# A change to a kernel

A Trainium2 kernel in Tile. Each change is traced through the code before it is run; then its result is given, and at the end why.

## The inputs

From the reference program:

~~~python
D_MODEL = 1024
BATCH = 1
SEQ = 512
DEPTH = 1
GLA_HEADS = 4
GLA_DK = 128
GLA_DV = 256
GLA_GATE_RANK = 16
GLA_TAU = 16.0
GLA_CHUNK = 64
NSA_HEADS = 8
NSA_GROUPS = 2
NSA_REP = NSA_HEADS // NSA_GROUPS
NSA_DH = 64
NSA_CMP_LEN = 32
NSA_CMP_STRIDE = 16
NSA_SLC_LEN = 64
NSA_N_SEL = 16
NSA_WINDOW = 512
NSA_Q_BLOCK = 128
D_FF = 2816
RMS_EPS = 1e-6
NEG = -1e30
GLA_QK_W = GLA_HEADS * GLA_DK
GLA_V_W = GLA_HEADS * GLA_DV
NSA_Q_W = NSA_HEADS * NSA_DH
NSA_KV_W = NSA_GROUPS * NSA_DH
NSA_GATE_W = NSA_HEADS * 3
IN_SPLITS = (GLA_QK_W, GLA_QK_W, GLA_V_W, GLA_V_W, GLA_GATE_RANK,
             NSA_Q_W, NSA_KV_W, NSA_KV_W, NSA_KV_W, NSA_KV_W, NSA_KV_W, NSA_KV_W,
             NSA_GATE_W, D_MODEL, D_MODEL)
IN_WIDTH = 4 * GLA_QK_W // 2 + 2 * GLA_V_W + GLA_GATE_RANK + NSA_Q_W + 6 * NSA_KV_W + NSA_GATE_W + 2 * D_MODEL
kernel_name = 'gla_nsa_hybrid_block'
_drawn_inputs = setup_inputs
def setup_inputs(seed: int = 0) -> dict:
    key = jax.random.key(seed)
    ks = jax.random.split(key, 24)
    f32 = jnp.float32
    def normal(k, shape, fan_in):
        return jax.random.normal(k, shape, f32) * (fan_in ** -0.5)
    def gain(k, shape):
        return 1.0 + 0.1 * jax.random.normal(k, shape, f32)
    Ld = DEPTH
    return {
        'x': jax.random.normal(ks[0], (BATCH, SEQ, D_MODEL), f32),
        'norm_mix_pre': gain(ks[1], (Ld, D_MODEL)),
        'norm_mix_post': gain(ks[2], (Ld, D_MODEL)),
        'norm_ffn_pre': gain(ks[3], (Ld, D_MODEL)),
        'norm_ffn_post': gain(ks[4], (Ld, D_MODEL)),
        'w_in': normal(ks[5], (Ld, D_MODEL, IN_WIDTH), D_MODEL),
        'gla_w_alpha2': normal(ks[6], (Ld, GLA_GATE_RANK, GLA_QK_W), GLA_GATE_RANK),
        'gla_b_alpha': 0.1 * jax.random.normal(ks[7], (Ld, GLA_QK_W), f32),
        'gla_norm_g': gain(ks[8], (Ld, GLA_DV)),
        'nsa_cmp_pe_k': 0.1 * jax.random.normal(ks[9], (Ld, NSA_CMP_LEN, NSA_DH), f32),
        'nsa_cmp_w1_k': normal(ks[10], (Ld, NSA_CMP_LEN * NSA_DH, NSA_DH), NSA_CMP_LEN * NSA_DH),
        'nsa_cmp_w2_k': normal(ks[11], (Ld, NSA_DH, NSA_DH), NSA_DH),
        'nsa_cmp_pe_v': 0.1 * jax.random.normal(ks[12], (Ld, NSA_CMP_LEN, NSA_DH), f32),
        'nsa_cmp_w1_v': normal(ks[13], (Ld, NSA_CMP_LEN * NSA_DH, NSA_DH), NSA_CMP_LEN * NSA_DH),
        'nsa_cmp_w2_v': normal(ks[14], (Ld, NSA_DH, NSA_DH), NSA_DH),
        'w_proj_gla': normal(ks[15], (Ld, GLA_V_W, D_MODEL), GLA_V_W),
        'w_proj_nsa': normal(ks[16], (Ld, NSA_Q_W, D_MODEL), NSA_Q_W),
        'w_out': normal(ks[17], (Ld, D_MODEL, D_MODEL), D_MODEL),
        'w_ffn_gate': normal(ks[18], (Ld, D_MODEL, D_FF), D_MODEL),
        'w_ffn_up': normal(ks[19], (Ld, D_MODEL, D_FF), D_MODEL),
        'w_ffn_down': normal(ks[20], (Ld, D_FF, D_MODEL), D_FF),
    }
def setup_inputs(seed=0):
    import zlib
    import numpy as np
    out = dict(_drawn_inputs(seed))
    spreads = {}
    factors = {'nsa_cmp_pe_k': 8.0}
    for name, (base, spread) in spreads.items():
        noise = np.random.default_rng([zlib.crc32(name.encode()), seed]).standard_normal(out[name].shape)
        drawn = base * np.exp(spread * noise) if base else spread * noise
        out[name] = jnp.asarray(drawn.astype(out[name].dtype))
    for name, factor in factors.items():
        out[name] = (out[name] * factor).astype(out[name].dtype)
    return out
~~~

## The kernel

This version passes the check below. Parts that the changes do not touch are left out, as marked.

~~~python
from contextlib import ExitStack, nullcontext
import concourse.bass as bass
import concourse.tile as tile
from concourse import mybir
from concourse._compat import with_exitstack
from concourse.masks import make_identity
F32 = mybir.dt.float32
F32R = mybir.dt.float32r
U8 = mybir.dt.uint8
AF = mybir.ActivationFunctionType
OP = mybir.AluOpType
AX = mybir.AxisListType
# ... lines 13 to 16 left out
NT = S // 128
# ... lines 18 to 29 left out
class Stream:
# ... lines 31 to 36 left out
    def fetch(self, raw, aps):
        at = 0
        for ap in aps:
            n = ap.shape[-1]
            if len(ap.shape) == 3:
                self.nc.sync.dma_start(raw.rearrange("p (k n) -> p k n", k=2)[:, :, at:at + n], ap)
            else:
                self.nc.sync.dma_start(raw[:, at:at + n], ap)
            at += n
    def ahead_to(self, n):
        while self.made < min(n, len(self.src)):
            i = self.made
            key, aps, cols = self.src[i]
            raw = self.pool.tile([128, 1024], F32, tag="wraw", bufs=3, name="wraw")
# ... lines 51 to 56 left out
                hi = self.pool.tile([128, 1024], F32R, tag="whi", bufs=2, name="whi")
                lo = self.pool.tile([128, 1024], F32R, tag="wlo", bufs=2, name="wlo")
            if cut < cols:
                for p, copy in zip(parts, (self.nc.vector.tensor_copy, self.nc.scalar.copy)):
                    copy(hi[:, p], raw[:, p])
                    self.nc.vector.tensor_tensor(out=lo[:, p], in0=raw[:, p], in1=hi[:, p].bitcast(F32),
                                                 op=OP.subtract)
# ... lines 64 to 67 left out
            if key in self.on_dma:
                self.nc.scalar.activation(out=lo[:, :cols], in_=raw[:, :cols], func=AF.Copy, scale=-1.0)
                self.nc.gpsimd.dma_start(lo[:, :cols], raw[:, :cols], accum_op=OP.add)
            else:
                self.nc.vector.tensor_tensor(out=lo[:, :cols], in0=raw[:, :cols], in1=hi[:, :cols].bitcast(F32),
                                             op=OP.subtract)
# ... lines 74 to 93 left out
def hybrid_block_kernel(ctx: ExitStack, tc: tile.TileContext, I, outT):
    nc = tc.nc
    act, dve, pool, pe = nc.scalar, nc.vector, nc.gpsimd, nc.tensor
    base = ctx.enter_context(tc.tile_pool(name="base", bufs=1, reuse_waits="tile"))
    wts = ctx.enter_context(tc.tile_pool(name="wts", bufs=1, side="right"))
    psum = ctx.enter_context(tc.tile_pool(name="psum", bufs=1, space=PSUM))
    def bank(tag):
        return psum.tile([128, 512], F32, tag=tag, bufs=2, name="ps_" + tag)
# ... lines 102 to 127 left out
    rs_x = base.tile([128, NT], F32, name="rs_x")
    tk = Stream(nc, wts, 1)
    for c in range(4):
        tk.plan(("tok", 0, c), I["w_tok"][0, :, c * 2 * TG:(c + 1) * 2 * TG], 2 * TG)
# ... lines 132 to 135 left out
    for c in range(4):
        tk.plan(("tok", 2, c), columns(c, (1, 0, 72), (2, 144, TG)), 2 * TC)
    tk.halved[("tok", 0, 0)] = TG
# ... lines 139 to 147 left out
    for key in with_gla + with_cmp + with_att + late:
# ... lines 149 to 151 left out
        elif kind == "pa":
            st.plan(key, I["w_proj"][n, :, 0:1024], 1024)
        elif kind == "pb":
# ... lines 155 to 165 left out
    def prod(ps, w, xh, xl, k0, kn, ktot, t=ALL):
# ... lines 167 to 180 left out
        ps = bank("mm")
        prod(ps, st.next(("h", n)), hh, hl, 0, KD, KD)
        return ps
    def split(hi, lo, src):
        act.copy(hi, src)
        dve.tensor_tensor(out=lo, in0=src, in1=hi.bitcast(F32), op=OP.subtract)
    def token_sums(acc, tag, blocks=range(NT)):
        ps = bank(tag)
# ... lines 189 to 193 left out
    def rsqrt_mean(out, ps, n, eps):
        with tc.high_priority():
            dve.tensor_scalar(out=out, in0=ps, scalar1=1.0 / n, scalar2=eps, op0=OP.mult, op1=OP.add)
            return pool.tensor_tensor(out=out, in0=out, in1=mhalf[:, 0:out.shape[1]], op=OP.pow)
    def over_partitions(rs, tag, blocks=range(NT), after=None):
        ps = bank(tag)
        with tc.issue_after(after.ins) if after else nullcontext():
# ... lines 201 to 207 left out
    for k in range(KD):
# ... lines 209 to 211 left out
        last = act.activation(out=hT[:, k, :], in_=X[:, k], func=AF.Copy, scale=g_pre[:, k:k + 1])
        dve.scalar_tensor_tensor(out=hTl[:, k, :], in0=X[:, k], scalar=g_pre[:, k:k + 1],
                                 in1=hT[:, k, :].bitcast(F32), op0=OP.mult, op1=OP.subtract)
    p_mid = tc.tile_pool(name="mid", bufs=1, reuse_waits="tile")
    mid = p_mid.__enter__()
# ... lines 217 to 244 left out
    def squares(ks, after):
        for k in ks:
            sq = acc_x if k == 0 else sqs[k % 4]
            with tc.issue_after(after.ins):
# ... lines 249 to 253 left out
    def tok_chunk(w, pss, width, c, blocks=range(NT)):
        wh, wl = w
        for i in blocks:
            t = slice(i * 128, (i + 1) * 128)
            for kk in range(2):
                k = 2 * c + kk
                cols = slice(kk * width, (kk + 1) * width)
                o = pss[i][:, 0:width]
                pe.matmul(o, hT[:, k, t], wh[:, cols], start=(k == 0), stop=False)
# ... lines 263 to 269 stand in the diff
    def in_dst(n):
        if n >= T_R:
            return rr[n - T_R]
        if n >= T_KV:
            b = "sw"[n - T_KV - 2]
            kst[b] = mid.tile([128, S], F32, tag="kst" + b, name="kst" + b)
            return kst[b]
        if n >= T_NQ:
# ... lines 278 to 281 left out
    graw, uraw, wf, queued = {}, {}, {}, {}
# ... lines 283 to 285 left out
            raw = urw[j % 2] if own else wts.tile([128, 1024], F32, tag="wraw", bufs=3, name="wraw")
            nc.sync.dma_start(raw, I["w_t"][pairs[j][i]])
            (graw, uraw)[i][j] = raw
    def minus_high(hi, lo, raw, src):
        act.copy(hi, raw)
        for a in range(0, raw.shape[-1], 512):
            c = slice(a, a + 512)
            act.activation(out=lo[:, c], in_=raw[:, c], func=AF.Copy, scale=-1.0)
            last = pool.dma_start(lo[:, c], src[:, c], accum_op=OP.add)
        return last
    def in_raw_forms(j, first=True, second=True):
        if first:
            hi, lo = slot_of(j, "a")
# ... lines 299 to 304 left out
        queued["pool"] = minus_high(hi, lo, uraw[j][:, 512:1024], I["w_t"][pairs[j][1], :, 512:1024])
        wf[j, "a22"] = (hi, lo)
    def in_sums(j):
# ... lines 308 to 310 left out
        dve.tensor_tensor(out=a[:, hi], in0=a[:, lo], in1=g[:, lo], op=OP.subtract)
        dve.tensor_tensor(out=u[:, lo], in0=g[:, lo], in1=u[:, lo], op=OP.subtract)
        dve.tensor_tensor(out=u[:, hi], in0=g[:, hi], in1=a[:, hi], op=OP.subtract)
    def slot_of(j, what):
        n = 3 * j + (1 if what == "a" else 0 if what == "s1" else 2)
        return slots[n % 5]
    def in_sum_forms(j, names):
        hi, lo = slot_of(j, names[0])
        src = uraw[j] if names[0] == "s3" else ssum[0]
        queued["cast"] = act.copy(hi, src)
        dve.tensor_tensor(out=lo, in0=src, in1=hi.bitcast(F32), op=OP.subtract)
# ... lines 322 to 324 left out
    h0, h1 = halves
    def x_of(name, q, low):
        if name in TF:
            return tform[name][low][:, q, :]
        k = q + (0 if name == "b11" else 4)
        return (hTl if low else hT)[:, k, h1 if name == "b22" else h0]
# ... lines 331 to 334 left out
    def in_unit(j):
        d1, d2 = [in_dst(n) for n in pairs[j]]
        r1, r2, rb, ra = [bank(tag)[:, 0:256] for tag in in_banks(j) for _ in range(2)]
        us = us2[0]
        def product(o, a, b, first):
            wh, wl = wf.pop((j, a))
            for q in range(4):
                c = slice(q * 128, (q + 1) * 128)
                for i, (w, low) in enumerate(((wh, False), (wh, True), (wl, False))):
                    pe.matmul(o, w[:, c], x_of(b, q, low), start=(first and q == 0 and i == 0),
                              stop=(q == 3 and i == 2), skip_group_check=True)
        def add(out, ps, b):
            return dve.tensor_tensor(out=out, in0=ps, in1=b, op=OP.add)
        product(r1, "a11", "b11", True)
        queued["us"] = act.copy(us[:, 0, :], r1)
        product(r2, "s2", "t2", True)
        add(us[:, 0, :], r2, us[:, 0, :])
        product(rb, "s3", "t3", True)
# ... lines 353 to 365 stand in the diff
            if T_NQ <= n < T_KV or n < T_GK:
                queued["dve"] = dve.scalar_tensor_tensor(out=t, in0=t, scalar=0.125 if n >= T_NQ else QSCALE, in1=rb_x,
                                                         op0=OP.mult, op1=OP.mult)
            else:
                queued["dve"] = dve.tensor_tensor(out=t, in0=t, in1=rb_x, op=OP.mult)
    def silu_r(ts):
        with tc.issue_after(gst["act"].ins), tc.issue_after(queued["us"].ins):
            for t in ts:
                gst["act"] = act.activation(out=t, in_=t, func=AF.Silu)
    lams = {}
    gst = {}
    def place(tag, shape, dt):
        return mid.tile(shape, dt, tag=tag, name="g_" + tag)
    def gates_low(tag):
# ... lines 380 to 387 stand in the diff
        dve.tensor_copy(w3[64:80, :], w_a2)
        dve.tensor_tensor(out=w3[32:48, :], in0=w_a2, in1=w3[0:16, :].bitcast(F32), op=OP.subtract)
        ps = bank(tag)
        for i in range(NT):
            pe.transpose(ps[0:16, i * 128:(i + 1) * 128], tokb[:, i, C_A:C_A + 16], ident)
# ... lines 393 to 399 stand in the diff
    def gates_in(hs, tag):
        for h in hs:
            ps = bank(tag)
            pe.matmul(ps, gst["w"][:, h * 128:(h + 1) * 128], gst["a"], start=True, stop=True)
            gst["act"] = act.activation(out=lams[h], in_=ps, func=AF.Abs, bias=b_alpha[:, h:h + 1])
            low = us2[1] if h == 3 else place(("qst2", "qst3", "ksts")[h], [128, S], F32)
            dve.tensor_scalar(out=low, in0=ps, scalar1=b_alpha[:, h:h + 1], scalar2=0.0, op0=OP.add, op1=OP.min)
            gst["low"].append(low)
    def gates_logs(f, **kw):
        with tc.issue_after(gst["act"].ins), tc.issue_after(queued["us"].ins):
# ... lines 410 to 420 stand in the diff
        if c == 1:
            squares(range(2, KD), tk.cast)
        if c == 2:
            in_load(0, (0,))
        if c < 3:
            tok_chunk(w, pss, TG, c)
        else:
            tok_chunk(w, pss, TG, c, range(0, 2))
            ps = token_sums([acc_x], "acc")
            rs_made = rsqrt_mean(rs_x, ps[:, 0:NT], D, EPS)
            tok_chunk(w, pss, TG, c, range(2, NT))
    x_rb = act.copy(rb_x, over_partitions(rs_x, "acc"))
    for i in range(NT):
        scaled(tok01[:, i, 0:TG], pss[i][:, 0:TG], i)
    t1, t2, t4 = [x.rearrange("p (k t) -> p k t", t=256) for x in (*ssum, urw[1])]
    b11, b12, b21, b22 = [X[:, k:k + 4, t] for k in (0, 4) for t in halves]
    slots = [None, sform0]
    def raw_sums():
        for k in range(KD):
            dve.tensor_scalar(out=X[:, k], in0=X[:, k], scalar1=g_pre[:, k:k + 1], scalar2=None, op0=OP.mult)
        dve.tensor_tensor(out=t1, in0=b12, in1=b11, op=OP.subtract)
        dve.tensor_tensor(out=t2, in0=b22, in1=t1, op=OP.subtract)
        dve.tensor_tensor(out=t4, in0=b21, in1=t2, op=OP.subtract)
        in_load(0, (1,))
        with tc.issue_after(x_rb.ins), tc.issue_after(rs_made.ins):
            in_raw_forms(0, second=False)
    def first_splits():
        t_split("t2", t2)
        t_split("t1", t1)
        dve.tensor_tensor(out=b12, in0=b22, in1=b12, op=OP.subtract)
        t_split("t3", b12)
    us2 = []
    def forms_room():
# ... lines 454 to 457 left out
        us2.append(s2.tile([128, 2, 256], F32, name="us"))
        us2.append(s2.tile([128, S], F32, name="low"))
        slots[0] = a
        slots.append(b)
        slots.extend([wts.tile([128, 1024], F32R, tag="w" + x, bufs=2, name="w" + x) for x in ("hi", "lo")]
                     for _ in range(2))
        return p
    def first_pair():
        t_split("t4", t4)
        in_load(1)
        with tc.issue_after(x_rb.ins), tc.issue_after(rs_made.ins):
# ... lines 469 to 472 left out
    for c in range(4):
        tok_chunk(tk.next(("tok", 2, c)), pss, TC, c)
        if c == 0:
            raw_sums()
        elif c == 1:
            first_splits()
            p_s2 = forms_room()
        elif c == 2:
            first_pair()
    with tc.issue_after(x_rb.ins), tc.issue_after(rs_made.ins):
        in_raw_forms(1, second=False)
    for i in range(NT):
        scaled(tok01[:, i, TG:512], pss[i][:, 0:72], i)
        scaled(tokb[:, i, :], pss[i][:, 72:TC], i)
    in_sum_forms(0, ("s3", "s4"))
    for j in range(NP):
        if j + 2 < NP:
            in_load(j + 2)
        in_unit(j)
        if j == NP - 1:
            with tc.issue_after(queued["us"].ins), tc.issue_after(queued["s3"].ins):
                st.ahead_to(1)
        after = queued["dve"]
        with tc.issue_after(after.ins), tc.issue_after(queued["pool"].ins):
            if j == 3:
                gates_low("tp")
            elif j == 4:
                gates_in((0, 1), "mm")
            elif j == 5:
                gates_in((2, 3), "tp")
        if j + 1 < NP:
            with tc.issue_after(queued["us"].ins):
                in_raw_forms(j + 1, first=False)
            with tc.issue_after(queued["s3"].ins):
                in_sums(j + 1)
            in_sum_forms(j + 1, ("s1", "s2"))
            in_sum_forms(j + 1, ("s3", "s4"))
        if j + 2 < NP:
            with tc.issue_after(queued["cast"].ins):
                in_raw_forms(j + 2, second=False)
        if j == 5:
            gates_logs(AF.Exp, scale=-1.0)
        elif j == 6:
# ... lines 516 to 522 stand in the diff
        warmed = act.activation(out=warm, in_=mhalf[:, 0:1], func=AF.Exp)
    def early(tag):
        return s1.tile([128, 1024], F32, tag=tag, name="e_" + tag)
    def cols(t, a, *dims):
        n = 1
        for d in dims:
            n *= d
        v = t[:, a:a + n]
        return v if len(dims) == 1 else v.rearrange("p (a b) -> p a b", b=dims[-1]) if len(dims) == 2 else \
            v.rearrange("p (a b c) -> p a b c", b=dims[1], c=dims[2])
    def gla_factors(h):
        lam = lams[h]
# ... lines 535 to 539 left out
        dve.tensor_tensor(out=dd, in0=last.to_broadcast([128, 8, 64]), in1=bb, op=OP.subtract)
        act.activation(out=e1, in_=lam, func=AF.Exp, scale=T)
        b2 = lam.rearrange("p (n two t) -> p n two t", two=2, t=64)
        d2 = dd.rearrange("p (n two) t -> p n two t", two=2)
        act.activation(out=e2[:, :, 0, :], in_=d2[:, :, 0, :], func=AF.Exp, scale=-T)
        act.activation(out=e2[:, :, 1, :], in_=b2[:, :, 1, :], func=AF.Exp, scale=-T)
        act.activation(out=dd, in_=dd, func=AF.Exp, scale=T)
        act.activation(out=el, in_=last.rearrange("p c o -> p (c o)"), func=AF.Exp, scale=T)
        el2 = el.rearrange("p (n two) -> p n two", two=2)
        dve.tensor_tensor(out=dec, in0=el2[:, :, 0], in1=el2[:, :, 1], op=OP.mult)
# ... lines 550 to 552 left out
        for s in (1, 0):
            dve.tensor_tensor(out=q4[:, :, 3 * s, :], in0=par(gq[h], s), in1=par(e1, s), op=OP.mult)
        dve.tensor_tensor(out=q4[:, :, 2, :], in0=par(gq[h], 0), in1=e2[:, :, 0, :], op=OP.mult)
        dve.tensor_tensor(out=kx[:, :, 1, :], in0=par(gk[h], 1), in1=e2[:, :, 1, :], op=OP.mult)
        pool.tensor_tensor(out=kx[:, :, 0, :], in0=par(gk[h], 0), in1=par(ddf, 0), op=OP.mult)
        pool.tensor_tensor(out=ku[:, :, 1, :], in0=par(gk[h], 1), in1=par(ddf, 1), op=OP.mult)
        pool.tensor_tensor(out=ku[:, :, 0, :], in0=kx[:, :, 0, :],
                           in1=el2[:, :, 1:2].to_broadcast([128, NT, 64]), op=OP.mult)
        pool.tensor_tensor(out=q4[:, :, 1, :], in0=q4[:, :, 3, :],
                           in1=el2[:, :, 0:1].to_broadcast([128, NT, 64]), op=OP.mult)
        gst[h] = [q4, kx, ku, dec]
    ea, eb, ec, ed = [early(tag) for tag in ("urw0", "urw1", "ssum", "uu0")]
    e1, e2 = cols(ea, 0, S), cols(ea, S, NT, 2, 64)
    dd2, q42 = [cols(eb, 0, 8, 64)], [cols(ec, 0, NT, 4, 64)]
    ku2, kx2 = [cols(eb, S, NT, 2, 64)], [cols(ed, 0, NT, 2, 64)]
    ats = [cols(ed, S, NT, 128)]
    pool.memset(ats[0], 0.0)
    pool.dma_start(ec[:, 0:128], I["triu"])
    with tc.issue_after(queued["s1"].ins):
# ... lines 572 to 577 stand in the diff
    al = p_al.__enter__().tile([128, 8, S], F32R, name="gla_lo")
    p_gt = tc.tile_pool(name="glat", bufs=1, reuse_waits="tile")
    gt = p_gt.__enter__()
    def value(h, n):
        return (tok01 if h < 2 else tok23)[:, n, (h % 2) * 256:(h % 2) * 256 + 256]
    dd2.append(gt.tile([128, 8, 64], F32, name="dd1"))
    q42.append(gt.tile([128, NT, 4, 64], F32, name="gq41"))
    for x, name in ((kx2, "gkx1"), (ku2, "gku1")):
        x.append(gt.tile([128, NT, 2, 64], F32, name=name))
# ... lines 587 to 593 stand in the diff
        at = ats[h % 2]
        ps = bank("tp")
        for n in range(NT):
            pe.matmul(ps[:, n * 128:(n + 1) * 128], kx[:, n].rearrange("p s t -> p (s t)"),
                      q4[:, n, 2:4, :].rearrange("p s t -> p (s t)"), start=True, stop=True)
        p4 = ps.rearrange("p (n c) -> p n c", c=128)
        queued["at"] = dve.copy_predicated(out=at, mask=triu8.unsqueeze(1).to_broadcast([128, NT, 128]), data=p4)
    def gla_turn(h):
        ku = gst[h][2]
        ps = bank("tp")
# ... lines 604 to 607 left out
        gst[h].append(kut)
    def gla_state(h):
        q4, kx, ku, dec, kut = gst[h]
# ... lines 611 to 613 left out
        for n, ps in enumerate(pss):
            pe.matmul(ps, kut[:, n, :], value(h, n), start=True, stop=True)
        for n, ps in enumerate(pss):
            if n == 0:
                act.copy(ss[:, 0, :], ps)
            else:
                dve.scalar_tensor_tensor(out=ss[:, n, :], in0=ss[:, n - 1, :], scalar=dec[:, n:n + 1],
                                         in1=ps, op0=OP.mult, op1=OP.add)
        gst[h].append(ss)
    def gla_out(h):
        q4, kx, ku, dec, kut, ss = gst[h]
        at = ats[h % 2]
        ps = [bank("sc"), bank("sc")]
        ssq = gt.tile([128, NT], F32, tag="gssq", bufs=2, name="gssq")
        o = gt.tile([128, NT, 256], F32, tag="go", bufs=1, name="go")
        for n in range(NT):
            out = ps[n // 2][:, (n % 2) * 256:(n % 2) * 256 + 256]
            pe.matmul(out, at[:, n, :], value(h, n), start=True, stop=(n == 0))
# ... lines 632 to 638 left out
        for n in range(NT):
            out = ps[n // 2][:, (n % 2) * 256:(n % 2) * 256 + 256]
            queued["o"] = act.activation(out=o[:, n, :], in_=out, func=AF.Copy, scale=rs[:, n:n + 1])
        gst[h] = o
    def gla_end(h):
        o = gst.pop(h)
        for f in range(2):
# ... lines 646 to 650 left out
            dve.scalar_tensor_tensor(out=sr, in0=ps, scalar=g_gla[:, f:f + 1], in1=rr[n], op0=OP.mult, op1=OP.mult)
            ah[n] = mid.tile([128, S], F32R, tag="r%d" % n, name="gla_hi%d" % n)
            split(ah[n], al[:, n, :], sr)
    def merge_gate(n, t, ps=None):
        if ps is None:
            ps = dense_h(n)
        dve.tensor_tensor(out=t, in0=ps, in1=rb_x, op=OP.mult)
        act.activation(out=t, in_=t, func=AF.Tanh, scale=0.5)
# ... lines 659 to 680 left out
    def run(key, ps=None):
        kind, n = key
        if kind == "pa":
# ... lines 684 to 686 left out
            dve.scalar_tensor_tensor(out=ta[n], in0=ta[n], scalar=1.0, in1=ps, op0=OP.add, op1=OP.mult)
        elif n >= T_MB:
            where = mid2 if n < T_MB + 4 else mixp if n < T_MB + 7 else mix2
            tb[n - T_MB] = merge_gate(n, where.tile([128, S], F32, name="tb%d" % (n - T_MB)), ps)
        elif n >= T_MA:
# ... lines 692 to 696 left out
    with tc.issue_after(warmed.ins):
        gla_factors(1)
    tok23 = gt.tile([128, NT, 512], F32, name="tok23")
    psb = []
    def values_step(c, i):
        if (c, i) == (0, 0):
            psb.extend(bank(t) for t in ("acc", "acc", "mm", "mm"))
        if i == 0:
# ... lines 705 to 718 stand in the diff
    for i, f in enumerate(fill):
        f()
        for g in when.pop(i, ()):
            g()
    for i in sorted(when):
        for g in when[i]:
            g()
    p_gt.__exit__(None, None, None)
# ... lines 727 to 738 left out
    act.activation(out=gates, in_=tokb[:, :, C_GATE:C_GATE + 24], func=AF.Tanh, scale=0.5)
    dve.tensor_scalar(out=gates, in0=gates, scalar1=0.5, scalar2=0.5, op0=OP.mult, op1=OP.add)
# ... lines 741 to 763 left out
    def compress_in(n):
        b = n - T_KV
        tmp = cin.tile([128, S], F32, tag="ctmp", bufs=1, name="ctmp")
        dve.tensor_tensor(out=tmp, in0=dense_h(n), in1=rb_x, op=OP.mult)
# ... lines 768 to 777 left out
    def compress():
        ps = bank("sc")
# ... lines 780 to 789 left out
        dve.tensor_scalar(out=bias[:, 1:2], in0=bias[:, 0:1], scalar1=0.5, scalar2=None, op0=OP.mult)
        for b in range(2):
            x = ps[kv[b], b * 65:b * 65 + 64]
            act.activation(out=th[kv[b], :], in_=x, func=AF.Tanh, scale=0.5, bias=bias[kv[b], 1:2])
            dve.tensor_scalar(out=z[kv[b], :], in0=x, scalar1=bias[kv[b], 0:1], scalar2=None, op0=OP.add)
        dve.scalar_tensor_tensor(out=hid.rearrange("p g n -> p (g n)"), in0=th, scalar=1.0, in1=z,
                                 op0=OP.add, op1=OP.mult)
# ... lines 797 to 799 left out
    def compress_out():
        hid = hids[0].rearrange("p g n -> p (g n)")
        ps = bank("sc")
        pe.matmul(ps[:, 0:64], cw2[0:64, :], hid[0:64, :], start=True, stop=True)
        for g in range(2):
            for r in range(2):
                act.activation(out=kdg[r * 64:(r + 1) * 64, g, r * 32:(r + 1) * 32],
                               in_=ps[r * 64:(r + 1) * 64, g * 32:(g + 1) * 32], func=AF.Copy, scale=0.5)
        ps = bank("sc")
        pe.matmul(ps[0:64, 0:64], hid[64:128, :], cw2[64:128, 0:64], start=True, stop=True)
        vs = cin.tile([32, 2, 64], F32, name="cvs")
        for g in range(2):
            dve.tensor_scalar(out=vs[:, g, :], in0=ps[g * 32:(g + 1) * 32, 0:64], scalar1=0.5, scalar2=None,
                              op0=OP.mult)
        for r in range(2):
            act.copy(vc3[r * 32:(r + 1) * 32, :, 0:64], vs)
        dve.tensor_tensor(out=vc3[64:96, :, 0:64], in0=vs, in1=vc3[0:32, :, 0:64].bitcast(F32), op=OP.subtract)
# ... lines 817 to 830 left out
    def cmp_softmax():
# ... lines 832 to 835 left out
        dve.tensor_tensor(out=f, in0=f, in1=m.unsqueeze(2).to_broadcast([128, 32, 32]), op=OP.subtract)
        act.activation(out=f, in_=f, func=AF.Exp)
        for i in range(NT):
            dve.tensor_tensor(out=pcs[:, i], in0=pcs[:, i],
                              in1=cmp_mask[:, i:i + 1, :].to_broadcast([128, HN, 32]), op=OP.mult)
# ... lines 841 to 843 left out
        dve.tensor_tensor(out=cz, in0=cz, in1=gate_cols(0), op=OP.mult)
        dve.tensor_tensor(out=f, in0=f, in1=z.unsqueeze(2).to_broadcast([128, 32, 32]), op=OP.mult)
# ... lines 846 to 858 left out
    def group_keys(g, b):
# ... lines 860 to 862 left out
        dve.tensor_tensor(out=kb[b][0:64, :], in0=kst[b][a, :], in1=ka[b][a, :].bitcast(F32), op=OP.subtract)
    def group_values(g, b):
# ... lines 865 to 867 left out
        dve.tensor_tensor(out=vv[b][:, :, 64:128], in0=v, in1=vv[b][:, :, 0:64].bitcast(F32), op=OP.subtract)
    heads = {}
    def head_setup(h):
# ... lines 871 to 876 left out
        dve.tensor_tensor(out=q1[o, :], in0=q[a, :], in1=q1[a, :].bitcast(F32), op=OP.subtract)
        act.copy(q3[0:64, :], q[a, :])
        dve.tensor_scalar(out=q3[64:66, :], in0=augq[64:66, :], scalar1=2.0 ** -(h + 1), scalar2=None,
                           op0=OP.mult)
# ... lines 881 to 884 left out
    def scores(h, b):
# ... lines 886 to 890 left out
        def part(blks, last):
# ... lines 892 to 901 left out
            for i in blks:
# ... lines 903 to 905 left out
                dve.tensor_tensor_reduce(out=o, in0=s, in1=causal[:, S - n:S], scale=-1.0, scalar=-NEG,
                                         op0=OP.add, op1=OP.min, accum_out=mx[:, i:i + 1])
                act.activation(out=o, in_=o, func=AF.Exp, scale=-1.0, bias=mx[:, i:i + 1],
                               accum_out=z[:, i:i + 1])
                col += n
            if last:
                dve.reciprocal(z, z)
                dve.tensor_tensor(out=z, in0=z, in1=gates[:, :, 3 * h + (1 if b == "s" else 2)], op=OP.mult)
                for i in range(NT):
                    n = 128 * (i + 1)
                    o = p[:, OFF[i]:OFF[i] + n]
                    dve.tensor_scalar(out=o, in0=o, scalar1=z[:, i:i + 1], scalar2=None, op0=OP.mult)
# ... lines 918 to 920 left out
    def head_compressed(h):
# ... lines 922 to 927 left out
        dve.tensor_tensor(out=c3[32:64, :], in0=pc[g][r, :], in1=ch[r, :].bitcast(F32), op=OP.subtract)
        c3s[h] = c3
    def head_start(h):
        ps = bank("acc")
# ... lines 932 to 935 left out
        ps = accs[h]
# ... lines 937 to 948 left out
        def add(k):
            ph, pl = parts.pop(k)
            r = slice(k * 128, S)
            end = b == "w" and k == NT - 1
            if not end:
                pe.matmul(ps[:, r], vv[b][:, k, :], ph[:, r], start=False, stop=False)
            pe.matmul(ps[0:64, r], vv[b][:, k, 0:64], pl[:, r], start=False, stop=False)
            if end:
                pe.matmul(ps[:, r], vv[b][:, k, :], ph[:, r], start=False, stop=True)
        return turn, add
    def head_end(h):
        j, e = h // 2, slice((h % 2) * 64, (h % 2) * 64 + 64)
        ps = accs.pop(h)
# ... lines 962 to 968 left out
        dve.tensor_tensor(out=bl[j][e, :], in0=t[e, :], in1=bh[j][e, :].bitcast(F32), op=OP.subtract)
# ... lines 970 to 984 left out
    def attention(fill):
        head_compressed(0)
        for i, (h, b) in enumerate(order_u):
# ... lines 988 to 990 left out
            elif h + 2 < HN:
# ... lines 992 to 1032 left out
    for n in range(8):
        ps = bank("sc")
        prod(ps, st.next(("pb", n)), lambda k: bh[k], lambda k: bl[k], 0, 4, 4)
        dve.scalar_tensor_tensor(out=tb[n], in0=tb[n], scalar=1.0, in1=ps, op0=OP.add, op1=OP.mult)
# ... lines 1037 to 1044 left out
    ffn = ctx.enter_context(tc.tile_pool(name="ffn", bufs=1, reuse_waits="tile"))
# ... lines 1046 to 1058 left out
    def w_slot(which):
        if which == "w":
            return (wts.tile([128, 1024], F32R, tag="whi", bufs=2, name="whi"),
                    wts.tile([128, 1024], F32R, tag="wlo", bufs=2, name="wlo"))
        tags = {"d0": ("d0h", "d0l"), "d1": ("d1h", "d1l"), "c": ("hl2", "hl3"), "u": ("uu", "uu"), "g3": ("g3h", "g3l"), "rw": ("rw", "rw")}[which]
        return tuple(wtile(t) for t in tags)
    for key, which in ((("o", 3), "rw"), (("o", 4), "u"), (("o", 5), "d0"), (("o", 6), "d1"),
                       (("g", 1), "g3"), (("u", 1), "u"), (("g", 2), "d1")):
# ... lines 1067 to 1079 left out
    def evac(ps, n, dst, g, t=ALL):
        act.activation(out=dst[n][:, t], in_=ps[:, t], func=AF.Copy, scale=g[:, n:n + 1])
    for n in range(3):
        ps = bank("mm")
# ... lines 1084 to 1088 left out
    sqh = {7: flat(ffn.tile([128, 2, 256], F32, tag="us", bufs=2, name="sqh7"))}
# ... lines 1090 to 1103 left out
        ps = token_sums([acc, sqh[7]], "tp", blocks[e])
        rsqrt_mean(rs1[:, 2 * e:2 * e + 2], ps[:, 2 * e:2 * e + 2], D, 4.0 * EPS)
    def resid(e, after=None):
        t = halves[e]
        rb = over_partitions(rs1, "tp", blocks[e], after)
        for k in range(KD):
# ... lines 1110 to 1112 left out
            dve.tensor_tensor(out=y, in0=y, in1=rb[:, t], op=OP.mult)
            dve.tensor_tensor(out=y, in0=y, in1=xs[i][:, j, t], op=OP.add)
            last = act.activation(out=hi, in_=y, func=AF.Copy, scale=g_fpre[:, k:k + 1])
            end = dve.scalar_tensor_tensor(out=lo, in0=y, scalar=g_fpre[:, k:k + 1], in1=hi.bitcast(F32),
                                           op0=OP.mult, op1=OP.subtract)
# ... lines 1118 to 1128 left out
        ps = token_sums([sq2[0]], "tp", blocks[e])
        return rsqrt_mean(rs2[:, r], ps[:, r], D, EPS)
    def norm2_scale(e, after):
        ps = over_partitions(rs2, "tp", blocks[e], after)
        return act.copy(rb_x[:, halves[e]], ps[:, halves[e]])
    def ffn_half(e, w, ps, ks=range(KD)):
# ... lines 1135 to 1160 left out
    def plain_out(n, pg, pu):
        a = ffn.tile([128, S], F32, tag="sl", bufs=2, name="fa")
        u = ffn.tile([128, 3, 256], F32, tag="wk", bufs=2, name="fu")[:, 0:2, :].rearrange("p a t -> p (a t)")
        dve.tensor_tensor(out=a, in0=pg, in1=rb_x, op=OP.mult)
        act.activation(out=a, in_=a, func=AF.Silu)
        dve.tensor_tensor(out=u, in0=pu, in1=rb_x, op=OP.mult)
        fr[n] = fraw(n)
        dve.tensor_tensor(out=fr[n], in0=a, in1=u, op=OP.mult)
    N0 = NPLAIN
    raws, forms = {}, {}
    SLOTS = ("d0", "d1", "c")
# ... lines 1172 to 1178 left out
            raw = wts.tile([128, 1024], F32, tag="wraw", bufs=3, name="wraw")
# ... lines 1180 to 1184 left out
    def dma_split(n, hi, lo, raw, src):
        with tc.issue_after(rb_made.ins) if n > N0 else nullcontext():
            act.copy(hi, raw)
        with tc.issue_after(rb_made.ins) if n > N0 else nullcontext():
            act.activation(out=lo, in_=raw, func=AF.Copy, scale=-1.0)
        with tc.issue_after(scale_made.ins):
# ... lines 1191 to 1200 left out
    def split_pair(n, t, names, after=None, on_dma=False, lo_after=None):
        hi, lo = next_slot()
        with tc.issue_after(after.ins) if after else nullcontext():
            act.copy(hi, t)
            if on_dma:
                act.activation(out=lo, in_=t, func=AF.Copy, scale=-1.0)
        if on_dma:
            pool.dma_start(lo, t, accum_op=OP.add)
        else:
            with tc.issue_after(lo_after.ins) if lo_after else nullcontext():
                dve.tensor_tensor(out=lo, in0=t, in1=hi.bitcast(F32), op=OP.subtract)
# ... lines 1212 to 1214 left out
    def sums_s(g, u, after=None):
        t = flat(ffn.tile([128, 2, S], F32, tag="sa", bufs=2, name="s12"))
        with tc.issue_after(after.ins) if after else nullcontext():
            dve.tensor_tensor(out=t[:, 0:512], in0=u[:, 0:512], in1=u[:, 512:1024], op=OP.add)
        dve.tensor_tensor(out=t[:, 512:1024], in0=t[:, 0:512], in1=g[:, 0:512], op=OP.subtract)
        return t
    def sums_t(g, u, s12):
        t = flat(ffn.tile([128, 2, S], F32, tag="sa", bufs=2, name="s34"))
        dve.tensor_tensor(out=t[:, 0:512], in0=g[:, 0:512], in1=u[:, 0:512], op=OP.subtract)
        dve.tensor_tensor(out=t[:, 512:1024], in0=g[:, 512:1024], in1=s12[:, 512:1024], op=OP.subtract)
        return t
    def prep_st(n, after=None):
# ... lines 1227 to 1229 left out
        split_pair(n, sums_t(g, u, s12), ("s3", "s4"))
    XF = {}
    def normed(e):
        for k in range(KD):
            dve.scalar_tensor_tensor(out=nb[k // 4][e][:, k % 4, :], in0=x1[k][:, halves[e]], scalar=g_fpre[:, k:k + 1],
                                     in1=rb_x[:, halves[e]], op0=OP.mult, op1=OP.mult)
    def x_form(name, segs, after=None):
        his, los = [], []
        for src, hi, lo in segs:
            with tc.issue_after(after.ins) if after else nullcontext():
                on_act = act.copy(hi, src)
            last = dve.tensor_tensor(out=lo, in0=src, in1=hi.bitcast(F32), op=OP.subtract)
# ... lines 1242 to 1246 left out
    def at(i):
        return flat(hT[:, 2 * i:2 * i + 2, :]), flat(hTl[:, 2 * i:2 * i + 2, :])
    def x_forms():
        seg = (slice(0, 512), slice(512, 1024))
        dve.tensor_tensor(out=b11, in0=b12, in1=b11, op=OP.subtract)
        t2 = flat(ffn.tile([128, 2, S], F32, tag="sa", bufs=2, name="t2"))
        dve.tensor_tensor(out=t2, in0=b22, in1=b11, op=OP.subtract)
        x_form("t2", [(t2, *at(1))])
        dve.tensor_tensor(out=b12, in0=b22, in1=b12, op=OP.subtract)
        hi_made, lo_made = x_form("t3", [(b12, *at(2))])
        split_pair(N0, s34, ("s3", "s4"), hi_made, False, lo_made)
        x_form("t1", [(b11, *at(3))], hi_made)
        def rest():
            dve.tensor_tensor(out=b21, in0=b21, in1=t2, op=OP.subtract)
# ... lines 1261 to 1264 left out
    def unit(n, between=None):
        tag = ("mm", "acc", "tp", "sc")[(n - N0 + 2) % 4]
        p1, p2 = bank(tag), bank(tag)
        r1, rb, r2, ra = p1[:, 0:256], p1[:, 256:512], p2[:, 0:256], p2[:, 256:512]
# ... lines 1269 to 1275 left out
        def add(out, ps, b):
            dve.tensor_tensor(out=out, in0=ps, in1=b, op=OP.add)
        us = ffn.tile([128, 2, 256], F32, tag="us", bufs=2, name="us")
# ... lines 1279 to 1281 left out
        def half_out(e, g):
            t = halves[e]
            act.activation(out=sl[:, t], in_=g, func=AF.Silu)
            dve.tensor_tensor(out=fr[n][:, t], in0=sl[:, t], in1=wk[:, 1 + e, :], op=OP.mult)
        product(r1, "a11", "b11", True)
        act.copy(us[:, 0, :], r1)
        product(r2, "s2", "t2", True)
        add(us[:, 0, :], r2, us[:, 0, :])
        product(rb, "s3", "t3", False)
        add(us[:, 1, :], rb, us[:, 0, :])
        end = between() if between else None
        product(ra, "s1", "t1", False)
        add(wk[:, 2, :], ra, us[:, 1, :])
# ... lines 1295 to 1297 left out
        add(wk[:, 1, :], rb, us[:, 0, :])
        product(ra, "s4", "b22", False)
        add(wk[:, 0, :], ra, us[:, 0, :])
# ... lines 1301 to 1305 left out
    h0, h1 = halves[1], halves[0]
# ... lines 1307 to 1313 left out
    def half_of(parts, i):
        cols = [x if len(x.shape) == 2 else flat(x) for x in parts]
        at = [(x, c) for x in cols for c in range(0, x.shape[1], 512)]
        x, c = at[i]
        return x[:, c:c + 512].rearrange("p (a t) -> p a t", t=256)[:, 0:min(2, KH - 2 * i), :]
    def dform(name, room_for, src, t):
        cols = [x if len(x.shape) == 2 else flat(x) for x in room_for]
        at = [x[:, c:c + 512] for x in cols for c in range(0, x.shape[1], 512)]
        parts = ([], [])
        for i in range(4):
            m = min(2, KH - 2 * i)
            hi, lo = [at[4 * j + i].rearrange("p (a t) -> p a t", t=256)[:, 0:m, :] for j in range(2)]
# ... lines 1326 to 1330 left out
    def down_t3(i):
        dve.tensor_tensor(out=left(i, h1), in0=right(i, h1), in1=left(i, h1), op=OP.subtract)
# ... lines 1333 to 1370 left out
    x_form("b11", [(b11, *at(0))])
# ... lines 1372 to 1412 left out
    with tc.issue_after(made["last"].ins):
# ... lines 1414 to 1420 left out
    for i in range(4):
        dve.tensor_tensor(out=half_of(t2d, i), in0=left(i, h1), in1=left(i, h0), op=OP.add)
# ... lines 1423 to 1428 left out
    def sub_t2(of, t, by):
        for i in range(4):
            dve.tensor_tensor(out=of(i, t), in0=by(i, t if by is of else h1), in1=half_of(t2d, i), op=OP.subtract)
    side = [
# ... lines 1433 to 1435 left out
        lambda: dform("t3", [quad(x, F32R, "dt3" + x) for x in ("d0h", "d0l", "e0", "e1")], left, h1),
# ... lines 1437 to 1446 left out
        raw = (wts.tile([128, 1024], F32, tag="wraw", bufs=3, name="wraw") if tag == "wraw"
               else flat(quad(tag, F32, "raw" + q)))
# ... lines 1449 to 1451 left out
    def dsum(u, name):
        r11, r12, r21, r22 = [draw[u, q] for q in ("11", "12", "21", "22")]
        if name == "s2":
            dve.tensor_tensor(out=r21, in0=r11, in1=r21, op=OP.subtract)
            x = flat(quad("a2", F32, "raws2"))[:, :KW]
            dve.tensor_tensor(out=x, in0=r22, in1=r21, op=OP.subtract)
            draw[u, "s3"], draw[u, "s2"] = r21, x
        elif name == "s1":
            dve.tensor_tensor(out=r11, in0=r11, in1=draw[u, "s2"], op=OP.add)
            draw[u, "s1"] = r11
        elif name == "s4":
            x = draw[u, "s2"]
            dve.tensor_tensor(out=x, in0=r12, in1=x, op=OP.subtract)
            draw[u, "s4"] = x
    USE = [("a11", "b11"), ("s2", "t2"), ("s3", "t3"), ("s1", "t1"), ("a22", "t4"), ("s4", "b22"), ("a12", "b21")]
# ... lines 1467 to 1469 left out
    after_form = {"s3": "21", "s1": "11", "a12": "12", "a22": "22"}
# ... lines 1471 to 1483 left out
        ps = bank("acc" if n % 2 == 0 else "tp")
# ... lines 1485 to 1494 left out
    def last_forms(i):
        if i == 0:
            dform("t4", [flat(x[:, 2 * i:2 * i + 2, :]) for i in range(2) for x in (hT, hTl)], right, h0)
        elif i == 9:
            for q in ("21", "11", "12", "22"):
                dload(3, q)
        elif i == 1:
            dform("b22", [flat(x[:, 2 * i:2 * i + 2, :]) for i in (2, 3) for x in (hT, hTl)], right, h1)
# ... lines 1503 to 1505 left out
    def add(out, a, b):
        return dve.tensor_tensor(out=out, in0=a, in1=b, op=OP.add)
    def pool_add(y, b):
        pool.tensor_tensor(out=y, in0=y, in1=b, op=OP.add)
    def down_product(j):
        u, a, b = seq[j]
        if a == "a11":
            tag = ("sc", "mm", "acc", "sc")[u]
            ps_of[u] = bank(tag), bank(tag)
            us_of[u] = ffn.tile([128, 2, 256], F32, tag="us", bufs=2, name="us")
        p1, p2 = ps_of[u]
        r1, rb, r2, ra = p1[:, 0:256], p1[:, 256:512], p2[:, 0:256], p2[:, 256:512]
        u2, u3 = us_of[u][:, 0, :], us_of[u][:, 1, :]
        ya, yb = y2[2 * u], y2[2 * u + 1]
        o, first = {"a11": (r1, True), "s2": (r2, True), "s3": (rb, False), "s1": (ra, False), "a12": (r1, False),
                    "a22": (rb, False), "s4": (ra, False)}[a]
# ... lines 1522 to 1529 left out
        elif a == "s2":
            add(u2, r2, u2)
            pool_add(yb[:, h0], u2)
            pool_add(ya[:, h1], u2)
        elif a == "s3":
            add(u3, rb, u2)
            pool_add(yb[:, h1], u3)
        else:
            y = {"s1": yb[:, h1], "a12": ya[:, h0], "a22": yb[:, h0], "s4": ya[:, h1]}[a]
# ... lines 1539 to 1552 left out
        ps = token_sums([acc, sq67[0][:, 1, :], sq67[0][:, 0, :]], "tp", blocks[e])
        rsqrt_mean(rs3[:, 2 * e:2 * e + 2], ps[:, 2 * e:2 * e + 2], D, EPS)
    def tail_out(e, rb, ks=range(KD), after=None):
        t = halves[e]
        for k in ks:
            with tc.issue_after(after.ins) if after else nullcontext():
                dve.scalar_tensor_tensor(out=y2[k][:, t], in0=y2[k][:, t], scalar=g_fpost[:, k:k + 1], in1=rb[:, t],
                                         op0=OP.mult, op1=OP.mult)
# ... lines 1561 to 1563 left out
    for j, (u, a, b) in enumerate(seq):
# ... lines 1565 to 1570 left out
        if u == 2 and a in ("s1", "s4", "a22", "a12"):
            down_square(5 if a in ("s1", "a22") else 4, h1 if a[0] == "s" else h0)
# ... lines 1573 to 1577 left out
        if u == 3 and a in ("s1", "s4", "a22", "a12"):
            tail_square(7 if a in ("s1", "a22") else 6, h1 if a[0] == "s" else h0)
        if (u, a) == (3, "s4"):
# ... lines 1581 to 1648 left out
    I = {n[3:]: nc.dram_tensor(n, v.shape, _mybir.dt.from_np(v.dtype), kind="ExternalInput").ap()
         for n, v in arrays.items()}
# ... lines 1651 to 1656 left out
~~~

## The check

Each version is built for the chip and then run in the instruction-level simulator with its race detector on. The run must end, and the outputs must be finite and agree with the reference within bounds. A version can fail by a data race, a semaphore race, a deadlock, NaN or inf, wrong values, a read of memory that it has not written, or a refusal by the build. The simulator fills memory that was never written with NaN and refuses most reads of bytes that still belong to an earlier tile. Tile gives a tile its slot at its first write; tiles of one tag take their slots in the order in which the code first writes them, while other ready work may be reordered; a deadlock over slots is found when the kernel is built.

## Change 1, to the kernel above

~~~diff
--- before.py
+++ after.py
@@ -263,7 +263,7 @@
                 pe.matmul(o, hTl[:, k, t], wh[:, cols], start=False, stop=False)
                 pe.matmul(o, hT[:, k, t], wl[:, cols], start=False, stop=(k == KD - 1))
     def scaled(out, ps, i):
-        act.activation(out=out, in_=ps, func=AF.Copy, scale=rs_x[:, i:i + 1])
+        return act.activation(out=out, in_=ps, func=AF.Copy, scale=rs_x[:, i:i + 1])
     pairs = [(T_GK + h, T_GQ + h) for h in range(HG)] + [(T_R + n, T_R + n + 1) for n in (0, 2, 4, 6)]
     pairs += [(T_NQ, T_NQ + 1), (T_NQ + 2, T_NQ + 3), (T_KV + 2, T_KV + 3)]
     NP = len(pairs)
@@ -353,13 +353,13 @@
         queued["s3"] = add(us[:, 1, :], rb, us[:, 0, :])
         if j == NP - 1:
             with tc.issue_after(queued["s3"].ins):
-                gates_sums((3,))
+                gates_minus(3)
         product(ra, "s1", "t1", True)
         queued["s1"] = add(d2[:, h1], ra, us[:, 1, :])
         product(rb, "a22", "t4", False)
         add(d2[:, h0], rb, us[:, 0, :])
         product(ra, "s4", "b22", False)
-        add(d1[:, h1], ra, us[:, 0, :])
+        queued["s4"] = add(d1[:, h1], ra, us[:, 0, :])
         product(r1, "a12", "b21", False)
         act.copy(d1[:, h0], r1)
         for n, t in zip(pairs[j], (d1, d2)):
@@ -380,8 +380,7 @@
         w_a2, keep = place("ksts", [16, 512], F32), place("kstw", [128, 8, 64], F32)
         aT, w3 = place("qst0", [80, S], F32R), place("qst1", [80, S], F32R)
         pool.dma_start(w_a2, I["w_alpha2"])
-        pool.memset(keep, 1.0)
-        pool.memset(keep[:, :, 0:1], 0.0)
+        make_keep(keep)
         dve.memset(aT.bitcast(F32), 0.0)
         dve.memset(w3.bitcast(F32), 0.0)
         dve.tensor_copy(w3[0:16, :], w_a2)
@@ -393,7 +392,7 @@
         act.copy(aT[0:16, :], ps[0:16, :])
         act.copy(aT[32:48, :], ps[0:16, :])
         dve.tensor_tensor(out=aT[64:80, :], in0=ps[0:16, :], in1=aT[0:16, :].bitcast(F32), op=OP.subtract)
-        gst.update(a=aT, w=w3, keep=keep, low=[])
+        gst.update(a=aT, w=w3, low=[])
         lam01 = tokv.tile([128, 2, S], F32, tag="lam01", name="lam01")
         for h in range(HG):
             lams[h] = (lam01, lam23)[h // 2][:, h % 2, :]
@@ -410,11 +409,15 @@
             for h in range(HG):
                 last = act.activation(out=lams[h], in_=lams[h], func=f, **kw)
         gst["act"] = last
-    def gates_sums(hs):
-        for h in hs:
-            dve.tensor_tensor(out=lams[h], in0=gst["low"][h], in1=lams[h], op=OP.subtract)
-            dve.tensor_tensor_scan(out=lams[h], data0=gst["keep"].rearrange("p c t -> p (c t)"), data1=lams[h],
-                                   initial=0.0, op0=OP.mult, op1=OP.add)
+    def gates_minus(h):
+        dve.tensor_tensor(out=lams[h], in0=gst["low"][h], in1=lams[h], op=OP.subtract)
+    def gates_scan(h):
+        dve.tensor_tensor_scan(out=lams[h], data0=gst["keep"].rearrange("p c t -> p (c t)"), data1=lams[h],
+                               initial=0.0, op0=OP.mult, op1=OP.add)
+    def make_keep(keep):
+        pool.memset(keep, 1.0)
+        pool.memset(keep[:, :, 0:1], 0.0)
+        gst["keep"] = keep
     pss = [bank(t) for t in ("mm", "mm", "sc", "sc")]
     for c in range(4):
         w = tk.next(("tok", 0, c))
@@ -516,7 +519,9 @@
             gates_logs(AF.Ln, bias=1.0)
         elif j in (7, 8, 9):
             with tc.issue_after(queued["s1"].ins):
-                gates_sums((j - 7,))
+                gates_minus(j - 7)
+                if j < 9:
+                    gates_scan(j - 7)
         if j in (9, 10):
             silu_r([rr[i ^ 1] for i in ((0, 1, 2, 3), (4, 5, 6, 7))[j - 9]])
     with tc.issue_after(gst["act"].ins):
@@ -572,6 +577,10 @@
         dve.tensor_copy(triu8, ec[:, 0:128])
     with tc.issue_after(warmed.ins):
         gla_factors(0)
+    make_keep(slot_of(NP - 2, "s3")[0].bitcast(F32)[:, 0:512].rearrange("p (c t) -> p c t", t=64))
+    with tc.issue_after(queued["s4"].ins):
+        for h in (2, 3):
+            gates_scan(h)
     p_s2.__exit__(None, None, None)
     p_tf.__exit__(None, None, None)
     p_al = tc.tile_pool(name="al", bufs=1, reuse_waits="tile", side="right")
@@ -587,7 +596,7 @@
     ats.append(gt.tile([128, NT, 128], F32, name="at1"))
     pool.memset(ats[1], 0.0)
     def gla_prep(h):
-        with tc.issue_after(queued["at"].ins), tc.issue_after(queued["o"].ins):
+        with tc.issue_after(queued["at"].ins), tc.issue_after(queued["o" if h == 2 else "tok"].ins):
             gla_factors(h)
     def gla_attn(h):
         q4, kx, ku, dec = gst[h]
@@ -705,14 +714,14 @@
             psb.append(st.next(("B", c)))
         tok_chunk(psb[-1], psb, TB, c, (i,))
         if c == 3:
-            scaled(tok23[:, i, :], psb[i], i)
+            queued["tok"] = scaled(tok23[:, i, :], psb[i], i)
     fill = [lambda c=c, i=i: values_step(c, i) for c in range(4) for i in range(NT)]
     q = Pieces(with_gla)
     fill += [lambda: q.fill(1)] * (8 * len(with_gla))
     when = {}
     for at, *steps in ((1, (gla_attn, 0), (gla_turn, 0)), (4, (gla_state, 0)),
                        (7, (gla_out, 0), (gla_attn, 1), (gla_turn, 1), (gla_prep, 2)), (10, (gla_state, 1), (gla_end, 0)),
-                       (13, (gla_out, 1), (gla_attn, 2), (gla_turn, 2), (gla_prep, 3)), (17, (gla_state, 2), (gla_end, 1)),
+                       (13, (gla_out, 1), (gla_attn, 2), (gla_turn, 2)), (17, (gla_state, 2), (gla_end, 1), (gla_prep, 3)),
                        (23, (gla_out, 2), (gla_attn, 3), (gla_turn, 3)), (29, (gla_state, 3), (gla_end, 2)),
                        (35, (gla_out, 3)), (43, (gla_end, 3))):
         when[at] = [lambda f=f, h=h: f(h) for f, h in steps]
~~~

### Trace

1. The diff, hunk by hunk.
- `scaled` now returns its ScalarE activation; no memory changes.
- In `in_unit` at `j == NP - 1`, `gates_sums((3,))` becomes `gates_minus(3)`. It touches `lams[3]` and `gst["low"][3]`, which is `us2[1]`.
- `queued["s4"]` records the add into `d1[:, h1]`.
- `gates_low` calls `make_keep(keep)` on the `"kstw"` tile and drops `keep=keep` from `gst.update`.
- `gates_sums` splits into `gates_minus` and `gates_scan`; `make_keep` is new and sets `gst["keep"]`.
- At j = 7, 8, 9 the subtraction for head j - 7 stays; the scan runs only for `j < 9`.
- After `gla_factors(0)`, a new mask is built in `slot_of(NP - 2, "s3")[0]`, and heads 2 and 3 are scanned behind `queued["s4"]`.
- `gla_prep` orders head 3 behind `queued["tok"]` in place of `queued["o"]`.
- `values_step` sets `queued["tok"]` at `c == 3`.
- `(gla_prep, 3)` moves from step 13 to the end of step 17.

2. Count of pairs. `HG` is used over four heads, so `pairs` holds 4 + 4 + 3 = 11 entries. NP = 11, and j runs from 0 to 10. This agrees with `j in (9, 10)` in the passing code.

3. Does every head still get one subtraction followed by one scan? Head 0 has minus and scan at j = 7, head 1 at j = 8. Head 2 has minus at j = 9 and its scan after the loop. Head 3 has minus inside `in_unit(10)` and its scan after the loop. All of these read and write `lams[h]` in place, so Tile's read-after-write tracking keeps minus before scan, and the Ln of `gates_logs` at j = 6 before both.

4. Does a reader of `lams[2]` or `lams[3]` come before the late scans? `gla_factors(0)` reads only `lams[0]`, and `gla_factors(1)` only `lams[1]`. `gla_prep(2)` runs at fill step 7 and `gla_prep(3)` at step 17, both traced after the new `for h in (2, 3): gates_scan(h)`. The tile `lam23` has to stay alive until those readers in the passing version too, so it is alive at the scans.

5. The first mask. `make_keep(keep)` runs at j = 3 with the same two memsets, and `gst["keep"] = keep` is set before the first scan at j = 7. `gst.update(a=aT, w=w3, low=[])` leaves that key alone. The last read of the `"kstw"` mask is now the scan at j = 8. The tag is next taken in `in_dst` for `T_KV + 3` at j = 10 (`"sw"[1]` gives `"kstw"`), so the slot is released earlier than before and no new slot wait arises.

6. Tags held by the `low` tiles. Head 2's `low` sits in `"ksts"`, read by `gates_minus(2)` at j = 9, and `kst["s"]` takes the tag at j = 10. That order is unchanged. Head 3's `low` is `us2[1]` in the `s2` pool, read in `in_unit(10)` as before.

7. Which buffer is the second mask? `slot_of(9, "s3")` gives n = 27 + 2 = 29, and 29 % 5 = 4. In `forms_room`, `slots` becomes `[a, sform0, b]` plus two pairs from `slots.extend`, so index 4 is the second pair `[whi tile, wlo tile]` from `wts`, and `[0]` is a `whi` tile of shape `[128, 1024]` F32R. The view `[:, 0:512]` is 2048 bytes of 4096 per partition, rearranged to 8 × 64, the same shape as the old mask. GpSimd writes SBUF with a 4-byte dtype, which is legal. No space is added.

8. Is slot 4 still in use as a weight form? Its users have n = 4, 9, 14, 19, 24, 29, that is (1, a), (3, s1), (4, s3), (6, a), (8, s1), (9, s3). Pair 10 uses n = 30, 31, 32, slots 0, 1, 2. Slot 3 is last used at n = 28 by (9, a). The last readers of slot 4 are the `s3` and `s4` products of `in_unit(9)`, and the memsets write columns in `[:, 0:512]` of the `whi` tile, which the `s3` product reads, so they get a write-after-read wait on the `s3` matmuls; the `s4` product reads the other 512 columns. The bytes were written under this tile and belong to it.

9. Does the longer life of that tile block the `whi` ring? The tag has `bufs=2`, and slots 3 and 4 hold both buffers. At j = 10, `st.ahead_to(1)` makes one item; by the printed lines its `whi` tile needs one free buffer. Slot 3 is released after `in_unit(9)`, and supplies it. The second item needs slot 4's buffer, which is now released only after the scans of heads 2 and 3. The question is whether the scans depend on that second item. They depend on the memsets, on `gates_minus(2)` and `gates_minus(3)`, and on the edge to `queued["s4"]` of pair 10. None of these reads a stream weight. In the printed code the next stream use is `st.next(("B", c))` in `values_step`, traced after the scans. No cycle forms. The lines 51 to 56 that choose the tiles and the stream's look-ahead depth are left out.

10. The bitcast. The scan reads the mask through the F32 view on VectorE, and no matmul reads this tile after the memsets, so no float32r operand is fed by them. Both SBUF inputs of the scan start at partition 0, so they share a quadrant. The two Pool memsets overlap in column 0 of each chunk, on the same partitions, so each Q7 core writes its own rows in both, and Tile also tracks the write-after-write.

11. Neighbours on the engines. The NoSync edge puts the scans behind the `s4` add on VectorE, and that add does not depend on them. On GpSimd the memsets wait only for matmuls of pair 9, which need nothing queued later on GpSimd. `p_s2` and `p_tf` close after the scans, and the mask lives in `wts`, which stays open.

12. Is `queued["tok"]` set before it is read? The fill index is 4c + i with NT = 4, so `c == 3` covers indices 12 to 15. `gla_prep(3)` runs at step 17 and finds the activation for i = 3. `gla_prep(2)` at step 7 uses `"o"`, set by `gla_out(0)` just before it. `queued["at"]` comes from `gla_attn(2)` at step 13.

13. Does the later `gla_prep(3)` collide with buffers of head 1? It rewrites the index-1 buffers `dd1`, `gq41`, `gkx1`, `gku1` and the shared `e1`, `e2`. The last read of head 1's `q4` is in `gla_out(1)` at step 13, earlier in trace order than step 17. Its results are first read by `gla_attn(3)` and `gla_turn(3)` at step 23. The dropped edge to `queued["o"]` carried no sync; the data edges remain. At step 17 `gla_state(2)` now reads head 2's `dec` before head 3's `dec` is made, which shortens the overlap. The allocation of `el` and `dec` stands in lines left out.

14. Weighing. No printed line gives a race, a stale read or a wrong scan order. The riskiest new access is the mask written into the `whi` tile of slot 4. It is closed by `slots[n % 5]`, which sends pair 10 to slots 0 to 2, and by the scans depending on no stream item. A slot deadlock or a refusal over the F32 write into an F32R tile ranks first among the residual risks. The version is expected to pass.

Verdict before the run: it passes the check (chance of passing: 77 in 100).

### Result

The version passed the check.

## Why change 1 passed

A near version deadlocked:

~~~text
DeadlockException: Deadlock detected!
Tile kstw_1738 (needed by I-1794, InstTensorTensor from kernel.py::347) is waiting for a slot of tag 'kstw' (without tag= or offset=, a tile's tag is its name) of pool 'mid' (bufs=1); all of that tag's slots are held by g_kstw_974.
Tile ksts_1737 (needed by I-1833, InstTensorCopy from kernel.py::361) is waiting for a slot of tag 'ksts' (without tag= or offset=, a tile's tag is its name) of pool 'mid' (bufs=1); all of that tag's slots are held by g_ksts_1239.
[cut]
~~~

From that version to this one (the hunks that bear on the fault; 3 others are left out):

~~~diff
--- before.py
+++ after.py
@@ -408,9 +410,13 @@
                 last = act.activation(out=lams[h], in_=lams[h], func=f, **kw)
         gst["act"] = last
-    def gates_sums(hs):
-        for h in hs:
-            dve.tensor_tensor(out=lams[h], in0=gst["low"][h], in1=lams[h], op=OP.subtract)
-            dve.tensor_tensor_scan(out=lams[h], data0=gst["keep"].rearrange("p c t -> p (c t)"), data1=lams[h],
-                                   initial=0.0, op0=OP.mult, op1=OP.add)
+    def gates_minus(h):
+        dve.tensor_tensor(out=lams[h], in0=gst["low"][h], in1=lams[h], op=OP.subtract)
+    def gates_scan(h):
+        dve.tensor_tensor_scan(out=lams[h], data0=gst["keep"].rearrange("p c t -> p (c t)"), data1=lams[h],
+                               initial=0.0, op0=OP.mult, op1=OP.add)
+    def make_keep(keep):
+        pool.memset(keep, 1.0)
+        pool.memset(keep[:, :, 0:1], 0.0)
+        gst["keep"] = keep
     pss = [bank(t) for t in ("mm", "mm", "sc", "sc")]
     for c in range(4):
@@ -512,7 +518,9 @@
         elif j == 6:
             gates_logs(AF.Ln, bias=1.0)
-        elif j in (7, 8):
+        elif j in (7, 8, 9):
             with tc.issue_after(queued["s1"].ins):
-                gates_sums((j - 7,))
+                gates_minus(j - 7)
+                if j < 9:
+                    gates_scan(j - 7)
         if j in (9, 10):
             silu_r([rr[i ^ 1] for i in ((0, 1, 2, 3), (4, 5, 6, 7))[j - 9]])
@@ -570,6 +578,8 @@
     with tc.issue_after(warmed.ins):
         gla_factors(0)
+    make_keep(slot_of(NP - 2, "s3")[0].bitcast(F32)[:, 0:512].rearrange("p (c t) -> p c t", t=64))
     with tc.issue_after(queued["s4"].ins):
-        gates_sums((2, 3))
+        for h in (2, 3):
+            gates_scan(h)
     p_s2.__exit__(None, None, None)
     p_tf.__exit__(None, None, None)
~~~

Pair 10 is `(T_KV + 2, T_KV + 3)`, so `in_dst` gives `d1` the tag `ksts` and `d2` the tag `kstw` in pool `mid`. The message states the rule: with `bufs=1`, a tile waits until the tag's holder is released. The holders were head 2's `low` (likely `g_ksts_1239`) and the first mask (`g_kstw_974`).

The near version ran `gates_sums((2, 3))` behind `queued["s4"]`, which is `add(d1[:, h1], ...)`. That add writes `d1`, which needs the `ksts` slot, and the slot's last reader, head 2's subtraction, was queued behind it. The message lists the wait for `ksts` at I-1833, an InstTensorCopy, which is likely `act.copy(d1[:, h0], r1)`, another write of `d1`. The scans behind the same edge held the mask, so `d2` never got `kstw`; I-1794 is likely the add into `d2[:, h1]`. The `s4` add comes after that add, because the `s4` product accumulates into the `ra` that it reads.

Two lines break these cycles. `gates_minus(j - 7)` at j = 9 makes the last read of `low` before pair 10 writes `d1`. `make_keep(slot_of(NP - 2, "s3")[0]...)` gives the late scans a mask outside `kstw`, whose last read is then the scan at j = 8. That slot is 29 % 5 = 4, and pair 10 uses slots 0, 1 and 2.

The kernel before the change also read the mask in `in_unit(10)`, but ahead of the first write of `d2`. No run on a chip is shown.

The trace in hindsight. Steps 5 and 6 decided it: both tags lose their last reader before pair 10 writes; steps 7 and 8 recount correctly. Step 14 ranked the `whi` mask riskiest, while the near deadlock lay on `ksts` and `kstw`.

Step 11 says the memsets "wait only for matmuls of pair 9". They also follow `act.copy(hi, src)` and the subtraction reading `hi.bitcast(F32)` in `in_sum_forms`, which come earlier in that chain and add no cycle.

Step 9 rested on left-out lines for the stream's tiles and depth, step 13 on left-out lines for head buffers and `dec`. The pass settles the `whi` slot doubt and the F32 memset into an F32R tile for the build and simulator only.

To carry over. When a read is moved later or put behind an `issue_after` edge, check whether its tile holds a `bufs=1` tag that the next tile needs for a write which the moved read now waits on. List every operand of the moved instruction, constant masks included.
